# Transformer layer with window pooling, gated convolution mixing and gated FFN

A Trainium2 kernel in raw Bass for eight cores, and a series of changes to it. Each change is traced through the code, then its result is given.

The kernel runs four windows of 512 prompt tokens, plus a small block of sample and meta tokens, through normalisation, a mixing stage of window sums and gated convolution, an output projection, and a gated FFN with a down projection. `Prog.op` records every instruction with read and write keys and makes it depend only on earlier recorded ones. `emit` then splits the record into one stream per engine, and `run_stream` places semaphore waits for those dependencies. TensorE accumulates into six PSUM banks `G`, ScalarE and VectorE evacuate and combine them, and Pool and SP issue the loads. Streamed weights rotate through `wslot`, while `w_out_sb` and `w_down_sb` are resident, and parts of `w_down_sb` serve as scratch until their weights arrive.

## The inputs

The reference program's inputs, by name, type and shape, before any split over the cores:

~~~text
x_prompt: float32 [8, 2048, 1024]
x_sample: float32 [128, 4, 1024]
state_pool: float32 [1, 128, 15, 512]
state_conv: float32 [1, 128, 2, 512]
state_ffn: float32 [1, 128, 2, 5632]
meta_tokens: float32 [16, 1024]
norm_mix: float32 [1, 1024]
w_in: float32 [1, 1024, 2048]
w_pool: float32 [1, 4, 128, 128]
pool_scale: float32 [1, 512]
conv_w: float32 [1, 3, 512]
w_out: float32 [1, 1024, 1024]
norm_ffn: float32 [1, 1024]
w_up: float32 [1, 1024, 5632]
ffn_conv_w: float32 [1, 3, 5632]
ffn_conv_b: float32 [1, 5632]
w_down: float32 [1, 2816, 1024]
norm_final: float32 [1024]
~~~

## The kernel

This version passes the check below. Parts that the changes do not touch are left out, as marked.

~~~python
from contextlib import ExitStack
import numpy as np
import concourse.bass as bass
import concourse.mybir as mybir
from concourse.bass_utils import run_bass_kernel_spmd
F32 = mybir.dt.float32
BF16 = mybir.dt.bfloat16
AF = mybir.ActivationFunctionType
ALU = mybir.AluOpType
D = 1024
NCORES = 8
SEQ = 2048
NMETA = 16
NSEQ = 16
DSEQ = 4
NPAD = 4
SOFF = NMETA + NPAD
NSM = SOFF + NSEQ * DSEQ
NQ = NSM // 4
DFF = 2816
NFF = 22
EPS = 1e-6
NST = 4
TW = 512
WINDOWS = (2, 4, 8, 16)
NSLOT = 8 + NFF
# ... lines 27 to 29 left out
NW = 4
NX = 5
C_G1, C_G2, C_PS, C_CW, C_FW, C_FB, NCST = 0, 8, 16, 20, 32, 164, 208
ENGS = ("pe", "act", "dve", "pool", "sp")
SAME_ENG_DIST = 1 << 30
# ... lines 35 to 45 left out
class Prog:
# ... lines 47 to 50 left out
    def op(self, eng, fn, reads=(), writes=(), dsem=None):
        deps = set()
        for k in reads:
            w = self.last_writer.get(k)
            if w is not None:
                deps.add(w)
        for k in writes:
            w = self.last_writer.get(k)
            if w is not None:
                deps.add(w)
            deps.update(self.readers.get(k, ()))
        idx = len(self.ops)
        self.ops.append(Op(eng, fn, deps, dsem, idx))
        for k in reads:
            self.readers.setdefault(k, []).append(idx)
        for k in writes:
            self.last_writer[k] = idx
            self.readers[k] = []
        return idx
    def emit(self, nc, final_wait_ops=()):
# ... lines 71 to 98 left out
        with ExitStack() as es:
            sems = {}
            for k in ["E_" + e for e in ENGS] + dsems:
                sems[k] = es.enter_context(nc.semaphore(k))
            block = es.enter_context(nc.Block())
            def run_stream(ename, eng):
                waited = {}
                for o in streams[ename]:
# ... lines 107 to 116 left out
                    for s, v in need.items():
                        if waited.get(s, 0) < v:
                            eng.wait_ge(sems[s], v)
                            waited[s] = v
                    ins = o.fn(eng)
                    if o.sig is not None:
                        ins.then_inc(sems[o.sig[0]], 16 if o.dsem is not None else 1)
                if ename == "sp":
                    for d in final_wait_ops:
                        s, v = ops[d].sig
                        if waited.get(s, 0) < v:
                            eng.wait_ge(sems[s], v)
                            waited[s] = v
            @block.tensor
            def _(e):
                run_stream("pe", e)
            @block.scalar
            def _(e):
                run_stream("act", e)
            @block.vector
            def _(e):
                run_stream("dve", e)
            @block.gpsimd
            def _(e):
                run_stream("pool", e)
            @block.sync
            def _(e):
                run_stream("sp", e)
def build_nc():
    nc = bass.Bass("TRN2", target_bir_lowering=False)
    def din(name, shape):
        return nc.dram_tensor(name, shape, F32, kind="ExternalInput").ap()
    def dout(name, shape):
        return nc.dram_tensor(name, shape, F32, kind="ExternalOutput").ap()
# ... lines 151 to 169 left out
    P = Prog()
    finals = []
    with ExitStack() as es:
        def sb(name, shape, dt=F32):
            return es.enter_context(nc.sbuf_tensor(name, shape, dt))
        def psum(name, shape, dt=F32):
            return es.enter_context(nc.psum_tensor(name, shape, dt))
# ... lines 177 to 194 left out
        sm_parts = []
        def sm(shape, keys, dt=F32):
            n = 1
            for d in shape:
# ... lines 199 to 244 left out
        ARENA = 5 * 1028
# ... lines 246 to 252 left out
        U = [carve(527) for _ in range(2)]
        AB = [carve(527) for _ in range(2)]
        GC = [carve(512)]
        CV = [carve(514) for _ in range(2)]
        TT = [carve(512) for _ in range(2)]
# ... lines 258 to 262 left out
        def wd_f32(q0, q1):
            return w_down_sb[:, 2 * q0:2 * q1, :].rearrange("p a b -> p (a b)").bitcast(F32)
# ... lines 265 to 280 left out
        G = [psum(f"G{i}", [128, TW]) for i in range(6)]
        TR = [psum(f"TR{i}", [128, 8, 128], BF16) for i in range(2)]
        TRF = [TR[i][:].rearrange("p a b -> p (a b)").bitcast(F32) for i in range(2)]
        NG = len(G)
# ... lines 285 to 289 left out
        def galloc(nref=1):
            assert gfree, "out of PSUM banks (program-order allocation)"
            i = gfree.pop(0)
            gref[i] = nref
            return i
        def gdone(i):
            gref[i] -= 1
            assert gref[i] >= 0
            if gref[i] == 0:
                gfree.append(i)
        def gk(g):
            return ("G", g)
        def gt(g):
            return ("Gt", g)
        def sub(g, k):
            return G[g][:, k * NSM:(k + 1) * NSM]
        S1T = ["arS1_dve", "arS1_pe", "arS1_pool"]
        S3T = ["arS3_act", "arS3_pool"]
        def cc(col):
            return cst_sb[:, col:col + 1]
        wslot += [sm_arena[:, r * D:(r + 1) * D].bitcast(BF16).rearrange("p (a b) -> p a b", b=256) for r in range(1, 8)]
# ... lines 311 to 313 left out
        alias_keys_x = sm_keys(0, D)
        x1 = [x1b[:, i, :] for i in range(4)] + [sm_arena[:, 0:D]]
        x1_first = [True]
        def xr_of(s, i):
            return (4 * s + i) % NX
        def load_x1(s, i):
            r = xr_of(s, i)
            r0 = (s * 4 + i) * 128
            extra = []
            if r == NX - 1 and x1_first[0]:
                x1_first[0] = False
                extra = alias_keys_x
            P.op("sp", lambda e: e.dma_start(out=x1[r], in_=xp[r0:r0 + 128, :]),
                 writes=[("x1", r)] + extra, dsem=f"D_x1_{r}")
        load_x1(0, 0)
        P.op("sp", lambda e: e.dma_start(out=cst_sb[:], in_=cst[:, :]), writes=["cst"], dsem="D_cst")
        for i in range(1, 4):
            load_x1(0, i)
        P.op("sp", lambda e: e.dma_start(out=xs_sb[0:NSM, :], in_=xsm[:, :]), writes=["xs"], dsem="D_xs")
        P.op("sp", lambda e: e.dma_start(out=stc_sb.rearrange("p a b c -> p (a b c)"), in_=st_conv[:, :]),
             writes=[("stc", j) for j in range(4)], dsem="D_stc")
        def t1_src(i):
            if i < 2:
                return xrot[i][:], [("xrot", i)]
            return xt1[i - 2], [("wdown", 3 + i)]
        def load_t1(i):
            dst, keys = t1_src(i)
            P.op("sp", lambda e: e.dma_start(out=dst, in_=xp[(4 + i) * 128:(5 + i) * 128, :]),
                 reads=[("W", i // 2)], writes=keys, dsem=f"D_xt1_{i}")
        def load_states_s1():
            for i in range(4):
                load_t1(i)
            P.op("sp", lambda e: e.dma_start(out=stp_sb.rearrange("p a b c -> p (a b c)"), in_=st_pool[:, :]),
                 writes=[("stp", j) for j in range(4)], dsem="D_stp")
        def load_states_s3():
            P.op("sp", lambda e: e.dma_start(out=stf_sb.rearrange("p a b c -> p (a b c)"), in_=st_ffn[:, :]),
                 reads=[("aT", 5, 0)], writes=[("stf", c) for c in range(44)], dsem="D_stf")
        def load_gfin():
            P.op("sp", lambda e: e.dma_start(out=gfin_sb[:], in_=gfin[:, :]), writes=["gfin", ("smscr", 1), ("Um", 2), ("UsN", 2), ("UsH", 2)], dsem="D_gfin")
        def mk_consts(e):
            for g, w in enumerate(WINDOWS):
                e.memset(invcnt[:, g, w - 1:16], 1.0 / w)
# ... lines 356 to 365 left out
        def mk_ident():
            t = gfin_sb[:, 0:128]
            P.op("pool", lambda e: e.memset(t, 0.0), writes=["gfin"])
            P.op("pool", lambda e: e.affine_select(out=t, in_=t, pattern=[[-1, 128]], compare_op=ALU.not_equal, fill=1.0,
                                                   base=0, channel_multiplier=1), reads=["gfin"], writes=["gfin"])
            P.op("pool", lambda e: e.tensor_copy(out=ident[:], in_=t), reads=["gfin"], writes=["ident"])
        wplan = list(range(NSLOT)) + list(range(8, NSLOT))
        for _ in range(NST - 2):
            wplan += list(range(NSLOT))
        resident = []
        def res_dma(dst, src, key, name):
            resident.append((dst, src, key, name))
        for q in range(4):
            res_dma(w_out_sb[:, 2 * q:2 * q + 2, :].rearrange("p a b -> p (a b)"),
                    w_out[:, q * 2 * D:(q + 1) * 2 * D], [("wo", 2 * q), ("wo", 2 * q + 1)], f"D_wout{q}")
        for q in range(11):
            res_dma(w_down_sb[:, 2 * q:2 * q + 2, :].rearrange("p a b -> p (a b)"),
                    w_down[:, q * 2 * D:(q + 1) * 2 * D], [("wdown", q)], f"D_wdown{q}")
        RES_AFTER = {4: (0, 1), 5: (2, 3), 7: (4,)}
        TMP0 = NW + 7
        LATE = list(range(9, 15))
        TMP_RES = {TMP0 + i: 5 + i for i in range(4)}
        W_AFTER = {0: [("x1", 0)], 1: [("x1", 2)], 2: [("W", 1)], 3: [("xrot", 1)], 4: [("wdown", 6)]}
        plan = []
        for wi in range(len(wplan)):
            plan.append(("w", wi))
            plan += [("r", r) for r in RES_AFTER.get(wi, ())]
        assert sorted([i for k, i in plan if k == "r"] + list(TMP_RES.values()) + LATE) == list(range(len(resident)))
        plan.reverse()
        free_slots = list(range(NW)) + list(TMP_RES)
        slot_of = {}
        alias_done = set()
        def pump(upto=None):
            while plan:
                kind, i = plan[-1]
                if upto is not None and kind == "w" and i >= upto:
                    return
                if kind == "r":
                    plan.pop()
                    dst, src, key, name = resident[i]
                    P.op("pool", lambda e, dst=dst, src=src: e.dma_start(out=dst, in_=src), writes=key, dsem=name)
                    continue
                if not free_slots:
                    return
                plan.pop()
                slot = free_slots.pop(0)
                slot_of[i] = slot
                extra = []
                if NW <= slot < TMP0 and slot not in alias_done:
                    alias_done.add(slot)
                    extra = alias_keys[slot]
                t = wplan[i]
                P.op("pool", lambda e, slot=slot, t=t: e.dma_start(
                    out=wslot[slot].rearrange("p a b -> p (a b)"), in_=w_str[t, :, :]),
                    reads=W_AFTER.get(i, []), writes=[("W", slot)] + extra, dsem=f"D_w{slot}")
        wuse = [0]
        def next_weights():
            wi = wuse[0]
            wuse[0] += 1
            return slot_of[wi]
        def load_res(r, extra=()):
            dst, src, key, name = resident[r]
            P.op("pool", lambda e: e.dma_start(out=dst, in_=src), writes=key + list(extra), dsem=name)
        def release(slot):
            if slot in TMP_RES:
                load_res(TMP_RES[slot], [("W", slot)])
                return
            free_slots.append(slot)
            pump()
        def norm_stats(src, nrows, junk, junkkey, srckeys, power=False):
            n = nctr[0]
            nctr[0] += 1
            P.op("act", lambda e: e.activation(out=junk, in_=src, func=AF.Square, accum_out=ss_all[0:nrows, n:n + 1]),
                 reads=srckeys, writes=[("ss", n), junkkey])
            if power:
                P.op("pool", lambda e: e.tensor_scalar(out=rs_all[0:nrows, n:n + 1], in0=ss_all[0:nrows, n:n + 1],
                                                       scalar1=1.0 / D, scalar2=EPS, op0=ALU.mult, op1=ALU.add),
                     reads=[("ss", n)], writes=[("rs", n)])
                P.op("pool", lambda e: e.tensor_tensor(out=rs_all[0:nrows, n:n + 1], in0=rs_all[0:nrows, n:n + 1],
                                                       in1=mhalf[0:nrows, :], op=ALU.pow),
                     reads=[("rs", n), "mhalf"], writes=[("rs", n)])
                return n
            P.op("act", lambda e: e.activation(out=rs_all[0:nrows, n:n + 1], in_=ss_all[0:nrows, n:n + 1], func=AF.Sqrt,
                                               scale=1.0 / D, bias=epst[0:nrows, :]),
                 reads=[("ss", n), "epst"], writes=[("rs", n)])
            return n
# ... lines 452 to 454 left out
        class Steps:
            def __init__(self, *fns):
                self.fns = list(fns)
            def step(self):
                self.fns.pop(0)()
            def __call__(self):
                while self.fns:
                    self.step()
        def norm_transpose(src, nrows, srckeys, hb, hk, dstT, col0, gcol, dstkeys, power=False, act_scale=False):
            hbv = hb[0:nrows, :]
            n = norm_stats(src, nrows, hbv, hk, srckeys, power)
            def scale():
                if act_scale:
                    if not power:
# ... lines 469 to 498 left out
        def v3(ap, b=4):
            return ap.rearrange("p (a b) -> p a b", b=b)
        hfree = [0, 1, 2]
        HKI = {("hb", i): i for i in range(3)}
# ... lines 503 to 511 left out
        def norm1_block(s, i, power=False, act_scale=False):
            if s == 0:
                src, sk = x1[i], [("x1", i)]
            elif s == 1:
                src, sk = t1_src(i)
            else:
                b = 4 * s + i
                src, sk = xrot[b % 2][:], [("xrot", b % 2)]
            hb, hk = next_hb()
            dst, keys = hT_of(s)
            return norm_transpose(src, 128, sk, hb, hk, dst, i * 128, C_G1, keys(i), power, act_scale)
        def mm_feat(slot, half, rhsT, rhs_keys, ncols, out_ap, g, nk=8, c0=0):
            def f(e):
                for k in range(nk):
                    ins = e.matmul(out_ap, lhsT=wslot[slot][:, k, half * 128:(half + 1) * 128],
                                   rhs=rhsT[:, k, c0:c0 + ncols], start=(k == 0), stop=(k == nk - 1))
                return ins
            P.op("pe", f, reads=[("W", slot)] + rhs_keys, writes=[g] if isinstance(g, tuple) else [gk(g), gt(g)])
        S1_PAIRS = S1_PAIRS_G
        POST_RANK = {("u", False): 0, ("u", True): 0, ("gb", True): 1, ("v", True): 2, ("gc", True): 3, ("gc", False): 1,
                     ("gb", False): 2}
        U_AT = ({3: (2.5, 1, 4), 2: (4, 2, 5), 1: (5, 4, 8), 0: (7, 7, 8)}, {3: (1,), 2: (2,), 1: (4,), 0: (8,)},
                {3: (0,), 2: (1,), 1: (4,), 0: (7,)})
        T0SET = dict(U=U, AB=AB, GC=GC, TT=TT, tag="", wd=[])
        class Stage1:
            def __init__(self, s):
                self.s = s
                self.small = (s == 0)
                self.bs = T1SET if s == 1 else T0SET
                self.src, keys = hT_of(s)
                self.keys = keys
                self.hkeys = [k for i in range(4) for k in keys(i)]
                self.slots = {}
                self.hold = []
                self.banks = {}
                self.pi = 0
            def cols(self, pi, slot, c0, c1):
                if pi not in self.banks:
                    self.banks[pi] = [galloc(), galloc()]
                gg = self.banks[pi]
                ks = [k for i in range(c0 // 128, c1 // 128) for k in self.keys(i)]
                for half in range(2):
                    mm_feat(slot, half, self.src, ks, c1 - c0, G[gg[half]][:, c0:c1], gg[half], c0=c0)
            def smalls(self, slot):
                i = trctr[0] % 2
                trctr[0] += 1
                for half in range(2):
                    mm_feat(slot, half, hTs, ["hTs"], NSM, TRF[i][:, half * NSM:(half + 1) * NSM], ("TR", i))
                return i
            def pair(self, slot, free):
                s, small, bs, pi = self.s, self.small, self.bs, self.pi
                self.pi += 1
                pair = S1_PAIRS[pi]
                if pi not in self.banks:
                    self.cols(pi, slot, 0, TW)
                gg = self.banks[pi]
                gsm = self.smalls(slot) if small else None
                for half, (kind, j) in enumerate(pair):
                    self.slots[(kind, j)] = (gg[half], gsm, half)
                if free:
                    release(slot)
                for half, (kind, j) in sorted(enumerate(pair), key=lambda t: POST_RANK[t[1][0], "v" in (pair[0][0], pair[1][0])]):
                    g = self.slots[(kind, j)][0]
                    if kind == "u":
                        main_u_out(j, g, bs)
                        rest = small_u(j, gsm, half) if small else None
                        fin_u = main_u(s, j, g, bs)
                        at = U_AT[min(s, 2)][j]
                        self.hold.append((at[0], fin_u))
                        if small:
                            cell = []
                            self.hold.append((at[1], lambda rest=rest, cell=cell: cell.append(rest())))
                            self.hold.append((at[2], lambda cell=cell: cell[0]()))
                    elif kind == "gc":
                        gc_out(g, gsm if small else None, half, bs)
                    elif kind == "v":
                        rest = small_cv(j, gsm, half) if small else None
                        main_cv(s, j, g, bs)
                        if rest is not None:
                            rest()
                    elif kind == "gb":
                        bj = j % 2
                        dst, dk = aT_of(s)
                        P.op("dve", lambda e, g=g, j=j, bj=bj, dst=dst: e.tensor_tensor(
                            out=dst[:, 4 + j, :], in0=G[g][:, :], in1=bs["TT"][bj], op=ALU.mult),
                            reads=[gk(g), ("TT" + bs["tag"], bj)] + bs["wd"],
                            writes=[dk(4 + j, i) for i in range(4)] + [gt(g), "arS1_dve"])
                        gdone(g)
                        if small:
                            P.op("dve", lambda e, gsm=gsm, half=half, j=j, bj=bj: e.tensor_tensor(
                                out=v3(aTs[:, 4 + j, :]), in0=v3(subT(gsm, half)), in1=Tcs[bj][:], op=ALU.mult),
                                reads=[("TR", gsm), ("Tcs", bj)], writes=[("aTs", 4 + j), ("TRt", gsm)])
                self.flush(pi)
            def flush(self, pi):
                for fn in [f for (at, f) in self.hold if at == pi]:
                    fn()
        def stage1(s):
            st = Stage1(s)
            for _ in S1_PAIRS:
                st.pair(next_weights(), True)
        def subT(i, half):
            return TRF[i][:, half * NSM:(half + 1) * NSM]
        def small_u(j, gsm, half):
            W = WINDOWS[j]
            b = (0, 2, 1, 0)[j]
            sc = j % 2
            um, us = Um[b], Us[b]
            sp_ap = subT(gsm, half)
            P.op("act", lambda e: e.activation(out=um[:, 15:31], in_=sp_ap[:, 0:16], func=AF.Copy),
                 reads=[("TR", gsm), "zeros"], writes=[("Um", b), ("TRt", gsm)])
            P.op("act", lambda e: e.activation(out=us[:, :, 15:19], in_=v3(sp_ap[:, SOFF:NSM]), func=AF.Copy),
                 reads=[("TR", gsm)], writes=[("UsN", b), ("TRt", gsm)])
            P.op("act", lambda e: e.activation(out=Usave[:, j, :], in_=um[:, 16:31], func=AF.Copy),
# ... lines 625 to 636 left out
                    def f(e, cur_m=cur_m, cur_s=cur_s, dst_m=dst_m, dst_s=dst_s, m=m, lo=lo):
                        e.tensor_tensor(out=dst_m[:, lo:31], in0=cur_m[:, lo:31], in1=cur_m[:, lo - m:31 - m], op=ALU.add)
                        return e.tensor_tensor(out=dst_s[:, :, lo:19], in0=cur_s[:, :, lo:19],
                                               in1=cur_s[:, :, lo - m:19 - m], op=ALU.add)
# ... lines 641 to 655 left out
            return rest
        def main_u_out(j, g, bs):
            b = j % 2
            u, tag = bs["U"][b], bs["tag"]
# ... lines 660 to 662 left out
        def main_u(s, j, g, bs):
            W = WINDOWS[j]
# ... lines 665 to 672 left out
            cell = [u]
            def adds():
                cur = u
                m = 1
                si = 0
                while m < W:
                    lo = 15 - (W - 2 * m)
                    dst = bs["AB"][si % 2]
                    P.op("dve", lambda e, cur=cur, dst=dst, m=m, lo=lo: e.tensor_tensor(
                        out=dst[:, lo:527], in0=cur[:, lo:527], in1=cur[:, lo - m:527 - m], op=ALU.add),
                        reads=uk + [ab] + S3T + bs["wd"], writes=[ab, "arS1_dve"])
                    cur = dst
                    m *= 2
                    si += 1
                cell[0] = cur
            def sums():
                adds()
                cur = cell[0]
                P.op("dve", lambda e: e.scalar_tensor_tensor(
                    out=dst_a[:, j, :], in0=cur[:, 15:527], scalar=1.0 / W, in1=u[:, 15:527], op0=ALU.mult,
                    op1=ALU.subtract),
                    reads=[ab, ("UN" + tag, b)] + S3T + bs["wd"], writes=[dk(j, i) for i in range(4)] + ["arS1_dve"])
            return sums
        def gc_out(g, gsm, half, bs):
            P.op("act", lambda e: e.activation(out=bs["GC"][0], in_=G[g][:, :], func=AF.Copy),
                 reads=[gk(g)] + S3T + bs["wd"], writes=["GC" + bs["tag"], gt(g)])
            gdone(g)
            if gsm is not None:
                P.op("act", lambda e: e.activation(out=GCs[:, :], in_=subT(gsm, half), func=AF.Copy),
                     reads=[("TR", gsm)], writes=["GCs", ("TRt", gsm)])
        def small_cv(j, g_v, h_v):
            b = j % 2
            x = Xcv[b]
            t = Tcs[b]
            v_ap = subT(g_v, h_v)
            P.op("dve", lambda e: e.tensor_tensor(out=x[:, :, 2:6], in0=v3(v_ap), in1=v3(GCs[:, :]), op=ALU.mult),
                 reads=[("TR", g_v), "GCs"], writes=[("XcvN", b), ("TRt", g_v)])
            P.op("act", lambda e: e.activation(out=CVsave[:, j, :], in_=x[:, 3, 4:6], func=AF.Copy),
                 reads=[("XcvN", b)], writes=[("CVsave", j)])
            def rest():
# ... lines 713 to 721 left out
                P.op("dve", lambda e: e.scalar_tensor_tensor(out=t[:], in0=x[:, :, 1:5], scalar=cc(C_CW + 3 * j + 1),
                                                              in1=t[:], op0=ALU.mult, op1=ALU.add),
                     reads=[("XcvN", b), ("XcvH", b), ("Tcs", b)], writes=[("Tcs", b)])
                P.op("dve", lambda e: e.scalar_tensor_tensor(out=t[:], in0=x[:, :, 2:6], scalar=cc(C_CW + 3 * j + 2),
                                                              in1=t[:], op0=ALU.mult, op1=ALU.add),
                     reads=[("XcvN", b), ("Tcs", b)], writes=[("Tcs", b)])
            return rest
        def main_cv(s, j, g_v, bs):
            b = j % 2
            cv = CV[b]
            t = bs["TT"][b]
            gcb = bs["GC"][0]
            tk = ("TT" + bs["tag"], b)
            P.op("act", lambda e: e.activation(out=cv[:, 0:2], in_=CVsave[:, j, :], func=AF.Copy),
                 reads=[("CVsave", j)] + S3T, writes=[("CVH", b)])
            P.op("dve", lambda e: e.tensor_tensor(out=cv[:, 2:514], in0=G[g_v][:, :], in1=gcb, op=ALU.mult),
                 reads=[gk(g_v), "GC" + bs["tag"]] + S3T + bs["wd"], writes=[("CVN", b), gt(g_v), "arS1_dve"])
            gdone(g_v)
            P.op("act", lambda e: e.activation(out=CVsave[:, j, :], in_=cv[:, 512:514], func=AF.Copy),
                 reads=[("CVN", b)], writes=[("CVsave", j), "arS1_pool"])
            if s < 2:
                P.op("act", lambda e: e.activation(out=t, in_=cv[:, 0:512], func=AF.Copy, scale=cc(C_CW + 3 * j)),
                     reads=[("CVN", b), ("CVH", b), "cst"] + S3T + bs["wd"], writes=[tk])
            else:
                P.op("dve", lambda e: e.tensor_scalar(out=t, in0=cv[:, 0:512], scalar1=cc(C_CW + 3 * j), scalar2=None,
                                                      op0=ALU.mult),
                     reads=[("CVN", b), ("CVH", b), "cst"] + S3T + bs["wd"], writes=[tk])
            P.op("dve", lambda e: e.scalar_tensor_tensor(out=t, in0=cv[:, 1:513], scalar=cc(C_CW + 3 * j + 1), in1=t,
                                                          op0=ALU.mult, op1=ALU.add),
                 reads=[("CVN", b), ("CVH", b), tk] + bs["wd"], writes=[tk])
            P.op("dve", lambda e: e.scalar_tensor_tensor(out=t, in0=cv[:, 2:514], scalar=cc(C_CW + 3 * j + 2), in1=t,
                                                          op0=ALU.mult, op1=ALU.add),
                 reads=[("CVN", b), tk] + bs["wd"], writes=[tk, "arS1_dve"])
        def mm_tok(lhsT_of_k, lkey_of_k, nrows, wsb, wkeys, korder, ngrp, ga, gb):
            nk = len(korder)
            per = (nk + ngrp - 1) // ngrp
            for gi in range(0, nk, per):
                ks = korder[gi:gi + per]
                def f(e, ks=ks, gi=gi):
                    for n, k in enumerate(ks):
                        first = (gi + n == 0)
                        lastk = (gi + n == nk - 1)
                        e.matmul(G[ga][0:nrows, :], lhsT=lhsT_of_k(k), rhs=wsb[:, k, 0:512], start=first, stop=lastk)
                        ins = e.matmul(G[gb][0:nrows, :], lhsT=lhsT_of_k(k), rhs=wsb[:, k, 512:1024],
                                       start=first, stop=lastk)
                    return ins
                P.op("pe", f, reads=[lkey_of_k(k) for k in ks] + list(wkeys), writes=[gk(ga), gk(gb), gt(ga), gt(gb)])
        def resid(dst, nrows, dkey, ga, gb):
            def f(e):
                e.tensor_tensor(out=dst[0:nrows, 0:512], in0=G[ga][0:nrows, :], in1=dst[0:nrows, 0:512], op=ALU.add)
                return e.tensor_tensor(out=dst[0:nrows, 512:1024], in0=G[gb][0:nrows, :], in1=dst[0:nrows, 512:1024],
                                       op=ALU.add)
# ... lines 774 to 777 left out
        WOUT_KEYS = [("wo", k) for k in range(8)]
        def load_wpool():
            P.op("sp", lambda e: e.dma_start(out=wp_f32, in_=w_pool[:, :]), writes=[("actT", 16, i) for i in range(4)]
                 + [("actT", 17, i) for i in range(4)], dsem="D_wpool")
# ... lines 782 to 786 left out
        def fold(g):
            gab = (galloc(), galloc())
            for h in range(2):
                P.op("pe", lambda e, h=h: e.matmul(G[gab[h]][:, :], lhsT=w_pool_sb[:, g, :],
                                                   rhs=w_out_sb[:, g, h * 512:(h + 1) * 512], start=True, stop=True),
                     reads=[("wpool", g), ("wo", g)], writes=[gk(gab[h]), gt(gab[h])])
            P.op("act", lambda e: e.activation(out=w_out_sb[:, g, 0:512], in_=G[gab[0]][:, :], func=AF.Copy),
                 reads=[gk(gab[0])], writes=[("wo", g), gt(gab[0])])
            P.op("act", lambda e: e.activation(out=w_out_sb[:, g, 512:1024], in_=G[gab[1]][:, :], func=AF.Copy),
                 reads=[gk(gab[1])], writes=[("wo", g), gt(gab[1])])
            gdone(gab[0])
            gdone(gab[1])
        WDOWN_KEYS = [("wdown", q) for q in range(11)]
        def mm_part(lhsT_of_k, lkey_of_k, nrows, wsb, wkeys, ks, first, last, ga, gb):
            def f(e):
                for n, k in enumerate(ks):
                    st, sp = first and n == 0, last and n == len(ks) - 1
                    e.matmul(G[ga][0:nrows, :], lhsT=lhsT_of_k(k), rhs=wsb[:, k, 0:512], start=st, stop=sp)
                    ins = e.matmul(G[gb][0:nrows, :], lhsT=lhsT_of_k(k), rhs=wsb[:, k, 512:1024], start=st, stop=sp)
                return ins
# ... lines 807 to 817 left out
        def s2_block(s, i):
            gab = (galloc(), galloc())
            s2_mm(s, i, S2_KORDER, True, True, gab)
            return s2_post(s, i, gab)
        def s2_small_mm(mid):
            ga, gb = galloc(), galloc()
            ks = S2_KORDER[:5]
            mm_part(lambda k: aTs[:, k, 0:NSM], lambda k: ("aTs", k), NSM, w_out_sb, WOUT_KEYS, ks, True, False, ga, gb)
            mid()
            ks = S2_KORDER[5:]
            mm_part(lambda k: aTs[:, k, 0:NSM], lambda k: ("aTs", k), NSM, w_out_sb, WOUT_KEYS, ks, False, True, ga, gb)
            return ga, gb
        def s2_small_post(ga, gb):
            resid(xs_sb, NSM, "xs", ga, gb)
            return norm_transpose(xs_sb[0:NSM, :], NSM, ["xs"], hs, "hs", aTs, 0, C_G2, [("aTs", k) for k in range(8)])
        t1ctr = [0]
        x3ctr = [0]
        def stage3(s, hook=None):
# ... lines 836 to 841 left out
            def small_mm(slot):
# ... lines 843 to 846 left out
                return i
            def post(j, gs, gsm):
                ti = t1ctr[0] % NT1P
                t1ctr[0] += 1
                tp = T1p[ti]
                kh = [("T1h", ti, h) for h in range(2)]
                kb = [("T1b", ti, h) for h in range(2)]
                kt = [("T1t", ti, h) for h in range(2)]
                cs = (j, NFF + j)
                ek = [("Esave", c) for c in cs]
                for h in range(2):
                    c, g = cs[h], gs[h]
                    P.op("act", lambda e, tp=tp, g=g, c=c, h=h: e.activation(
                        out=tp[:, h, 2:514], in_=G[g][:, :], func=AF.Identity, scale=cc(C_FW + 3 * c), bias=cc(C_FB + c)),
                        reads=[gk(g), "cst"] + S1T, writes=[kb[h], kt[h], gt(g)])
                def tail():
                    P.op("act", lambda e: e.activation(out=EsV[:, :, j, :], in_=tp[:, :, 512:514], func=AF.Copy),
                         reads=kt, writes=ek + ["arS3_act"])
                    P.op("act", lambda e: e.activation(out=tp[:, 1, 0:512], in_=tp[:, 1, 0:512], func=AF.Silu),
                         reads=[kh[1], kb[1]], writes=[kh[1], kb[1]])
                    P.op("pool", lambda e: e.tensor_tensor(out=actT[:, j, :], in0=tp[:, 1, 0:512], in1=tp[:, 0, 0:512],
                                                           op=ALU.mult),
                         reads=kh + kb, writes=[("actT", j, i) for i in range(4)] + ["arS3_pool"])
                def rest(gsm=gsm):
                    nonlocal prev_tail
                    if small:
                        if j + 1 < NFF:
                            small_A(j + 1, gsm)
                        tsm, ktt = small_bufs(j)[1], small_bufs(j)[4]
                        P.op("act", lambda e: e.activation(
                            out=tp[:, :, 0:2], in_=tsm[:, :, NMETA // 4, 0:2], func=AF.Copy),
                            reads=[(ktt, 0), (ktt, 1)] + S1T, writes=kh)
                    else:
                        P.op("act", lambda e: e.activation(out=tp[:, :, 0:2], in_=EsV[:, :, j, :], func=AF.Copy),
                             reads=ek + S1T, writes=kh)
                    if prev_tail is not None:
                        prev_tail()
                    for h in range(2):
                        c, g = cs[h], gs[h]
                        P.op("dve", lambda e, g=g, c=c, h=h: e.scalar_tensor_tensor(
                            out=tp[:, h, 1:513], in0=G[g][:, :], scalar=cc(C_FW + 3 * c + 1), in1=tp[:, h, 1:513],
                            op0=ALU.mult, op1=ALU.add),
                            reads=[gk(g), kh[h], kb[h], kt[h], "cst"], writes=[kh[h], kb[h], kt[h], gt(g)])
                    for h in range(2):
                        c, g = cs[h], gs[h]
                        if last:
                            P.op("dve", lambda e, g=g, c=c: e.tensor_copy(out=OFp[:, c, :], in_=G[g][:, 510:512]),
                                 reads=[gk(g)], writes=[("OFp", c), gt(g)])
                        P.op("dve", lambda e, g=g, c=c, h=h: e.scalar_tensor_tensor(
                            out=tp[:, h, 0:512], in0=G[g][:, :], scalar=cc(C_FW + 3 * c + 2), in1=tp[:, h, 0:512],
                            op0=ALU.mult, op1=ALU.add),
                            reads=[gk(g), kh[h], kb[h], "cst"], writes=[kh[h], kb[h], gt(g)])
                        gdone(g)
                    prev_tail = tail
                    if small:
                        if j + 1 < NFF:
                            small_B(j + 1)
                        small_C(j)
                return rest
            for j in range(NFF):
                slot = nslot
                gs = [galloc(), galloc()]
                if small and j == 0:
                    for half in range(2):
                        mm_feat(slot, half, aT, akeys, TW, G[gs[half]][:, :], gs[half])
                    hook(0)
                    slot0, rest0 = slot, post(0, gs, None)
                    nslot = next_weights()
                    continue
                for half in range(2):
                    mm_feat(slot, half, aT, akeys, TW, G[gs[half]][:, :], gs[half])
                if small and j == 1:
                    rest = post(j, gs, None)
                    hook(1)
                    small_A(0, small_mm(slot0))
                    release(slot0)
# ... lines 923 to 973 left out
        def small_C(j):
# ... lines 975 to 977 left out
            P.op("pool", lambda e: e.tensor_tensor(out=v3(actTs[:, j, :]), in0=t[:, 1], in1=t[:, 0], op=ALU.mult),
                 reads=[(ktt, 0), (ktt, 1)], writes=[("actTs", j)])
        def final_norm_store(dst, nrows, dkey, junk, junkkey, out_ap, src_rows, dsem):
            n = norm_stats(dst[0:nrows, :], nrows, junk, junkkey, [dkey])
            def out():
# ... lines 983 to 998 left out
        ALLK = list(range(NFF))
# ... lines 1000 to 1014 left out
                def f(e, h=h, hs_=hs_):
                    for k in ALLK:
                        ins = e.matmul(G[g[h]][:, :], lhsT=actT[:, k, i * 128:(i + 1) * 128], rhs=w_down_sb[:, k, hs_],
                                       start=(k == 0), stop=(k == NFF - 1))
                    return ins
# ... lines 1020 to 1050 left out
            def n1(i):
                return norm1_block(nx2, i) if nx2 is not None else (lambda: None)
# ... lines 1053 to 1127 left out
        def sample_state_outputs_s1():
            finals.append(P.op("sp", lambda e: e.dma_start(out=o_pool_s[:, :], in_=stp_sb.rearrange("p a b c -> p (a b c)")),
                               reads=[("stp", j) for j in range(4)], dsem="D_o4"))
            finals.append(P.op("sp", lambda e: e.dma_start(out=o_conv_s[:, :], in_=stc_sb.rearrange("p a b c -> p (a b c)")),
                               reads=[("stc", j) for j in range(4)], dsem="D_o5"))
        def sample_state_outputs():
            finals.append(P.op("sp", lambda e: e.dma_start(out=o_ffn_s[:, :], in_=stf_sb.rearrange("p a b c -> p (a b c)")),
                               reads=[("stf", c) for c in range(44)], dsem="D_o6"))
        def prompt_state_outputs():
            finals.append(P.op("sp", lambda e: e.dma_start(out=o_pool_p[:, :], in_=Usave[:].rearrange("p a b -> p (a b)")),
                               reads=[("Usave", j) for j in range(4)], dsem="D_o1"))
            finals.append(P.op("sp", lambda e: e.dma_start(out=o_conv_p[:, :], in_=CVsave[:].rearrange("p a b -> p (a b)")),
                               reads=[("CVsave", j) for j in range(4)], dsem="D_o2"))
            finals.append(P.op("sp", lambda e: e.dma_start(out=o_ffn_p[:, :], in_=OFp[:].rearrange("p a b -> p (a b)")),
                               reads=[("OFp", c) for c in range(44)], dsem="D_o3"))
        P.op("dve", lambda e: e.memset(epst[:], EPS), writes=["epst"])
        P.op("dve", lambda e: e.memset(mhalf[:], -0.5), writes=["mhalf"])
        P.op("act", lambda e: e.activation(out=ss_all[:, 63:64], in_=epst[:], func=AF.Sqrt), reads=["epst"],
             writes=[("ss", 63)])
        mk_ident()
        pump(1)
        P.op("pool", mk_consts, writes=["invcnt", "zeros", ("smscr", 1), ("Um", 2)] + [("aTs", k) for k in range(8)])
        pump(2)
        load_states_s1()
        load_wpool()
        pump()
        def keep_busy(n):
            def f(e):
                for _ in range(n):
                    ins = e.matmul(G[5][:, 0:128], lhsT=ident[:], rhs=ident[:], start=True, stop=True)
                return ins
            P.op("pe", f, reads=["ident"], writes=[gk(5), gt(5)])
        keep_busy(48)
        nb = [norm1_block(0, 0), norm1_block(0, 1)]
        nb[0].step()
# ... lines 1163 to 1171 left out
        S, T = Stage1(0), Stage1(1)
# ... lines 1173 to 1186 left out
        S.pair(ws[1], False)
        def S_main(pi):
            ws.append(next_weights())
            S.cols(pi, ws[pi], 0, TW)
        def S_pair():
            if S.pi not in S.banks:
                S_main(S.pi)
            S.pair(ws[S.pi], False)
        def T_pair():
            T.pair(ws[T.pi], True)
# ... lines 1197 to 1204 left out
        nt[2].step()
        nt[3].step()
        S.flush(2.5)
        scale_wpool()
        S_pair()
        S_pair()
        for i in range(3):
            T_pair()
            fold(i)
            if i == 0:
                load_res(9)
                load_res(10)
            S_pair()
        S.flush(8)
        sample_state_outputs_s1()
        load_states_s3()
        load_x1(1, 0)
        T_pair()
        fold(3)
        T_pair()
        n2 = [s2_block(0, 0)]
        T_pair()
        n2.append(s2_block(0, 1))
        n2[0].step()
        T_pair()
        n2[0].step()
        n2.append(s2_block(0, 2))
        n2[1].step()
        n2.append(s2_block(0, 3))
        n2[1].step()
        n2[2].step()
        T_pair()
        n2[3].step()
        n2[2].step()
        load_gfin()
        gab_s = s2_small_mm(n2[3].step)
        T.flush(8)
        for r in LATE[2:]:
            load_res(r)
        n1s = {}
        def n1_start(i):
            n1s[i] = norm1_block(2, i, True, True)
        def n1_scale(i):
            n1s[i].step()
            load_xrot(2 if i < 2 else 3, (i + 2) % 4)
        def n1_turn(i):
            n1s[i].step()
        N1_AT = {}
        for i, j0 in ((0, 2), (1, 4), (2, 9), (3, 11)):
            for fn, dj in ((n1_start, 0), (n1_scale, 2), (n1_turn, 4)):
                N1_AT.setdefault(j0 + dj, []).append((fn, i))
        def s3_hook(j):
            if j == 0:
                n2.append(s2_small_post(*gab_s))
            elif j == 1:
                n2[4]()
        def n1_hook(j):
            for fn, i in N1_AT.get(j, ()):
                fn(i)
        for s in range(NST):
            last = (s == NST - 1)
            if s == 0:
                stage3(0, s3_hook)
                sample_state_outputs()
                window0()()
                continue
            stage3(s, n1_hook if s == 1 else None)
            if last:
                prompt_state_outputs()
# ... lines 1274 to 1288 left out
def _col(v, n):
    return np.ascontiguousarray(np.asarray(v, np.float32).reshape(n, 128).T)
_NC_CACHE = {}
def kernel(x_prompt, x_sample, state_pool, state_conv, state_ffn, meta_tokens,
# ... lines 1293 to 1343 left out
    R = res.results
# ... lines 1345 to 1357 left out
~~~

## The check

Each version is built for the chip and then run in the instruction-level simulator with its race detector on. The run must end, and the outputs must be finite and agree with the reference within bounds. A version can fail by a data race (a PSUM bank conflict among them), a semaphore race, a deadlock, NaN or inf, wrong values, a read of memory that it has not written, or a refusal by the build. The simulator fills memory that was never written with NaN and refuses most reads of bytes that still belong to an earlier tile.

## Change 1, to the kernel above

~~~diff
--- before.py
+++ after.py
@@ -692,6 +692,8 @@
                     out=dst_a[:, j, :], in0=cur[:, 15:527], scalar=1.0 / W, in1=u[:, 15:527], op0=ALU.mult,
                     op1=ALU.subtract),
                     reads=[ab, ("UN" + tag, b)] + S3T + bs["wd"], writes=[dk(j, i) for i in range(4)] + ["arS1_dve"])
+            if tag:
+                adds()
             return sums
         def gc_out(g, gsm, half, bs):
             P.op("act", lambda e: e.activation(out=bs["GC"][0], in_=G[g][:, :], func=AF.Copy),
@@ -739,13 +741,9 @@
             gdone(g_v)
             P.op("act", lambda e: e.activation(out=CVsave[:, j, :], in_=cv[:, 512:514], func=AF.Copy),
                  reads=[("CVN", b)], writes=[("CVsave", j), "arS1_pool"])
-            if s < 2:
-                P.op("act", lambda e: e.activation(out=t, in_=cv[:, 0:512], func=AF.Copy, scale=cc(C_CW + 3 * j)),
-                     reads=[("CVN", b), ("CVH", b), "cst"] + S3T + bs["wd"], writes=[tk])
-            else:
-                P.op("dve", lambda e: e.tensor_scalar(out=t, in0=cv[:, 0:512], scalar1=cc(C_CW + 3 * j), scalar2=None,
-                                                      op0=ALU.mult),
-                     reads=[("CVN", b), ("CVH", b), "cst"] + S3T + bs["wd"], writes=[tk])
+            P.op("dve", lambda e: e.tensor_scalar(out=t, in0=cv[:, 0:512], scalar1=cc(C_CW + 3 * j), scalar2=None,
+                                                  op0=ALU.mult),
+                 reads=[("CVN", b), ("CVH", b), "cst"] + S3T + bs["wd"], writes=[tk])
             P.op("dve", lambda e: e.scalar_tensor_tensor(out=t, in0=cv[:, 1:513], scalar=cc(C_CW + 3 * j + 1), in1=t,
                                                           op0=ALU.mult, op1=ALU.add),
                  reads=[("CVN", b), ("CVH", b), tk] + bs["wd"], writes=[tk])
~~~

The change makes `main_u` call `adds()` at once for the tagged buffer set, keeping the call inside `sums`, and moves the first convolution tap of `main_cv` from ScalarE to VectorE for `s < 2`, so that every `s` uses VectorE. Two things are to be checked: whether the deferred `adds()` in `sums` rebuilds `AB` from a `U` that still holds block `j`, and whether the new `tensor_scalar` is ordered against every other access to `TT` and `CV`.

The immediate `adds()` reads `uk` and writes key `ab`; it never writes `U`. The held `sums` still opens with its own `adds()`, which starts from `cur = u`. Each step writes columns `lo:527` with `lo = 15 - (W - 2 * m)`, and the next step's `lo - m` equals the previous `lo`. Every `AB` column it reads has therefore just been rewritten, and the `scalar_tensor_tensor` is recorded directly after it. Neither `main_u_out` nor any `flush` moves, so the held call reads the same `U[j % 2]` contents as in the kernel above. The extra pass is redundant.

The `tensor_scalar` reads `("CVN", b)` and `("CVH", b)`, whose last writers fill `cv[:, 2:514]` and `cv[:, 0:2]`. Writing `tk` orders it after the earlier writer of `TT[b]` and after the `gb` multiply that read it. Both later taps read and write `tk`. The next writer of `CV[b]` finds it among the readers. The last tap writes `"arS1_dve"`, a member of `S1T`, so stage 3's `tp` writes wait for the whole chain.

Verdict: it passes the check.

Result: the version passed the check.

## Change 2, to the kernel above

~~~diff
--- before.py
+++ after.py
@@ -908,8 +908,12 @@
                 gs = [galloc(), galloc()]
                 if small and j == 0:
                     for half in range(2):
-                        mm_feat(slot, half, aT, akeys, TW, G[gs[half]][:, :], gs[half])
+                        mm_feat(slot, half, aT, [("aT", k, i) for k in range(8) for i in range(3)], 384,
+                                G[gs[half]][:, 0:384], gs[half])
                     hook(0)
+                    for half in range(2):
+                        mm_feat(slot, half, aT, [("aT", k, 3) for k in range(8)], 128,
+                                G[gs[half]][:, 384:512], gs[half], c0=384)
                     slot0, rest0 = slot, post(0, gs, None)
                     nslot = next_weights()
                     continue
@@ -1147,10 +1151,9 @@
         mk_ident()
         pump(1)
         P.op("pool", mk_consts, writes=["invcnt", "zeros", ("smscr", 1), ("Um", 2)] + [("aTs", k) for k in range(8)])
-        pump(2)
+        pump()
         load_states_s1()
         load_wpool()
-        pump()
         def keep_busy(n):
             def f(e):
                 for _ in range(n):
~~~

The change splits the `j == 0` matmuls of `stage3(0)` into columns 0:384 and 384:512 around `hook(0)`, and issues the full `pump()` before `load_states_s1` and `load_wpool`. Two things are to be checked: whether both column ranges of each `G` bank hold complete sums when `post(0, gs, None)` reads them, and whether the earlier `pump()` DMAs stay ordered against transfers sharing their buffers or `W_AFTER` keys.

`mm_feat` runs `k` from 0 to 7 with `start=(k == 0)`. For each half, the first call fills columns 0:384 and the second, with `c0=384`, fills the remaining 128 of `TW`. The Trainium skill's page "PSUM — Partial Sum Buffer" says that such a start clears the bank's has-written bits and no data, and that matmuls land in issue order. The first group already has its eight products, and nothing adds to columns 0:384 afterwards. Both calls write `gk(g)`, so the `post` read follows the second call, which follows the first. All four `n2` blocks take both steps before `stage3(0)`, and `release(slot0)` waits until `j == 1`.

`free_slots` starts as 0–3 and 11–14, so `pump()` records w1–w7 and residents 0–4, then stops at w8. Their write keys are disjoint from those of `load_t1`, `stp` and `load_wpool`. For w3 and w4, `("xrot", 1)` and `("wdown", 6)` now have no writer; `load_t1(1)` and `load_t1(3)` wait for them as readers instead. The kernel above keeps these contents live together, so no bytes overlap. Every dependency points to an earlier op, so no cycle forms.

Verdict: it passes the check.

Result: the version passed the check.

## Change 3, to the kernel above

This one passes the check and is taken as given; a later change starts from it.

~~~diff
--- before.py
+++ after.py
@@ -570,6 +570,8 @@
                     self.slots[(kind, j)] = (gg[half], gsm, half)
                 if free:
                     release(slot)
+                if bs["tag"]:
+                    self.flush(pi)
                 for half, (kind, j) in sorted(enumerate(pair), key=lambda t: POST_RANK[t[1][0], "v" in (pair[0][0], pair[1][0])]):
                     g = self.slots[(kind, j)][0]
                     if kind == "u":
@@ -601,7 +603,8 @@
                             P.op("dve", lambda e, gsm=gsm, half=half, j=j, bj=bj: e.tensor_tensor(
                                 out=v3(aTs[:, 4 + j, :]), in0=v3(subT(gsm, half)), in1=Tcs[bj][:], op=ALU.mult),
                                 reads=[("TR", gsm), ("Tcs", bj)], writes=[("aTs", 4 + j), ("TRt", gsm)])
-                self.flush(pi)
+                if not bs["tag"]:
+                    self.flush(pi)
             def flush(self, pi):
                 for fn in [f for (at, f) in self.hold if at == pi]:
                     fn()
@@ -686,12 +689,15 @@
                     si += 1
                 cell[0] = cur
             def sums():
-                adds()
+                if not tag:
+                    adds()
                 cur = cell[0]
                 P.op("dve", lambda e: e.scalar_tensor_tensor(
                     out=dst_a[:, j, :], in0=cur[:, 15:527], scalar=1.0 / W, in1=u[:, 15:527], op0=ALU.mult,
                     op1=ALU.subtract),
                     reads=[ab, ("UN" + tag, b)] + S3T + bs["wd"], writes=[dk(j, i) for i in range(4)] + ["arS1_dve"])
+            if tag:
+                adds()
             return sums
         def gc_out(g, gsm, half, bs):
             P.op("act", lambda e: e.activation(out=bs["GC"][0], in_=G[g][:, :], func=AF.Copy),
~~~

## Change 4, on top of change 3

This one passes the check and is taken as given; later changes start from it.

~~~diff
--- before.py
+++ after.py
@@ -689,15 +689,12 @@
                     si += 1
                 cell[0] = cur
             def sums():
-                if not tag:
-                    adds()
+                adds()
                 cur = cell[0]
                 P.op("dve", lambda e: e.scalar_tensor_tensor(
                     out=dst_a[:, j, :], in0=cur[:, 15:527], scalar=1.0 / W, in1=u[:, 15:527], op0=ALU.mult,
                     op1=ALU.subtract),
                     reads=[ab, ("UN" + tag, b)] + S3T + bs["wd"], writes=[dk(j, i) for i in range(4)] + ["arS1_dve"])
-            if tag:
-                adds()
             return sums
         def gc_out(g, gsm, half, bs):
             P.op("act", lambda e: e.activation(out=bs["GC"][0], in_=G[g][:, :], func=AF.Copy),
~~~

## Change 5, on top of change 4

~~~diff
--- before.py
+++ after.py
@@ -1150,10 +1150,9 @@
         mk_ident()
         pump(1)
         P.op("pool", mk_consts, writes=["invcnt", "zeros", ("smscr", 1), ("Um", 2)] + [("aTs", k) for k in range(8)])
-        pump(2)
+        pump()
         load_states_s1()
         load_wpool()
-        pump()
         def keep_busy(n):
             def f(e):
                 for _ in range(n):
@@ -1214,9 +1213,6 @@
         for i in range(3):
             T_pair()
             fold(i)
-            if i == 0:
-                load_res(9)
-                load_res(10)
             S_pair()
         S.flush(8)
         sample_state_outputs_s1()
~~~

The change issues the full `pump()` before `load_states_s1` and `load_wpool`, and removes the `load_res(9)` and `load_res(10)` calls from the `T_pair`/`fold` loop. Two things are to be checked: whether the earlier `pump()` DMAs stay ordered against `load_t1` transfers through the `W_AFTER` keys, and whether every part of `w_down_sb` receives its weights before the down projection reads it.

`pump()` now records w3 and w4 before any writer of `("xrot", 1)` or `("wdown", 6)` exists, so their `W_AFTER` entries add no wait. They become readers instead, and `load_t1(1)` and `load_t1(3)` wait for them. The slots handed out are the same eight, 0–3 and 11–14, and every dependency still points backwards, so this half holds.

`resident` numbers `w_out` 0–3 and `w_down` 4–14, with number 4 + q covering slabs 2q and 2q + 1. `RES_AFTER` issues 0–4, `release` issues 5–8 through `TMP_RES`, and `for r in LATE[2:]` issues 11–14. Nothing issues 9 or 10, yet the `assert` counts the whole of `LATE`, so the build accepts the plan.

Slabs 10–13 of `w_down_sb` thus keep what `load_t1(2)` and `load_t1(3)` wrote under `("wdown", 5)` and `("wdown", 6)`: fp32 tokens, 4096 bytes per partition each. The loop over `ALLK` reads them as bf16 weights. Half of those values are low halves of fp32 words, and about one low half in 256 has an all-ones exponent. The down projection reads NaN weights; a chip would multiply by the same bits.

Verdict: it produces NaN or inf.

Result: the version produced NaN or inf.

~~~text
NonfiniteError: w_down_sb has 137 nan elements, 0.20904541015625%
~~~
